# A change to a kernel

A Trainium2 kernel in raw Bass. Each change is traced through the code before it is run; then its result is given, and at the end why.

## The inputs

From the reference program:

~~~python
D_MODEL = 1024
BATCH = 1
SEQ = 1024
DEPTH = 2
N_MIXERS = 2
EXPAND = 2
D_INNER = EXPAND * D_MODEL
HEAD_SIZE = 64
N_HEADS = D_INNER // HEAD_SIZE
LORA_DECAY = 64
LORA_A = 64
LORA_V = 32
N_LERP = 6
CONV_WIDTH = 3
N_RWKV = (DEPTH + 1) // 2
N_CONV = DEPTH // 2
RMS_EPS = 1e-6
GN_EPS = 64e-5
L2_EPS = 1e-12
DEPTH_2 = 1
D_MIX = D_MODEL
ATT_HEADS = 8
ATT_HEAD_DIM = 64
ATT_WIDTH = ATT_HEADS * ATT_HEAD_DIM
KV_LATENT = 128
IDX_HEADS = 8
IDX_DIM = 32
TOPK_MAX = 256
Q_BLOCK = 128
SSM_WIDTH = D_MIX - ATT_WIDTH
GROUP_CH = 16
N_GROUPS = SSM_WIDTH // GROUP_CH
STATE = 64
DT_MIN = 0.001
DT_MAX = 0.1
LN_EPS = 1e-5
DEEPNORM_ALPHA = (2 * DEPTH_2) ** 0.25
DEEPNORM_BETA = (8 * DEPTH_2) ** -0.25
SPLITS = (ATT_WIDTH, KV_LATENT, IDX_HEADS * IDX_DIM, IDX_DIM, IDX_HEADS, ATT_WIDTH, SSM_WIDTH, SSM_WIDTH)
D_IN = sum(SPLITS)
_drawn_inputs = setup_inputs
def setup_inputs(seed=0):
    out = dict(first_inputs(seed))
    for name, value in second_inputs(seed + 1).items():
        if name != "x":
            out[name + "_2"] = value
    return out
def setup_inputs(seed=0):
    import zlib
    import numpy as np
    out = dict(_drawn_inputs(seed))
    spreads = {}
    factors = {'a_w1': 4.399,
     'a_w2': 4.371,
     'a_lnw': 4.951,
     'a_lnb': 4.961,
     'b_norm': 2.926,
     'final_norm': 2.872,
     'kv_norm_g_2': 8.0,
     'w_uk_2': 3.329,
     'w_uv_2': 2.762,
     'log_dt_2': 64.0,
     'a_re_2': 64.0,
     'a_im_2': 64.0,
     'b_re_2': 64.0,
     'b_im_2': 64.0,
     'c_re_2': 64.0,
     'c_im_2': 64.0,
     'b_glu_2': 64.0,
     'ln_b_2': 5.699}
    for name, (base, spread) in spreads.items():
        noise = np.random.default_rng([zlib.crc32(name.encode()), seed]).standard_normal(out[name].shape)
        drawn = base * np.exp(spread * noise) if base else spread * noise
        out[name] = __import__('jax').numpy.asarray(drawn.astype(out[name].dtype))
    for name, factor in factors.items():
        out[name] = (out[name] * factor).astype(out[name].dtype)
    return out
~~~

## The kernel

This version passes the check below. Parts that the changes do not touch are left out, as marked.

~~~python
import math
from contextlib import ExitStack
import concourse.bass as bass
from concourse import mybir
F32 = mybir.dt.float32
F32R = mybir.dt.float32r
ACT = mybir.ActivationFunctionType
ALU = mybir.AluOpType
P = 128
SEQ = 1024
D = 1024
DI = 2048
ND = D // P
NF = DI // P
HEAD = 64
HALF = 512
NHALF = SEQ // HALF
CH = 64
NCH = 4
# ... lines 20 to 23 left out
RMS_EPS = 1e-6
# ... lines 25 to 41 left out
    k.update((n, scratch[i]) for i, n in enumerate(("b16", "b32", "b64", "work")))
# ... lines 43 to 50 left out
        def select(t, compare, base, pattern, mult, fill, blocks=None):
# ... lines 52 to 69 left out
        step(nc.gpsimd.tensor_tensor(work[:, :], k["ident"][:, :], work[:, :], ALU.add))
        by_head("center", work)
        for name, base in (("upper_incl", 0), ("upper", -1)):
# ... lines 73 to 91 left out
def rwkv_block(nc, d, yd, base):
    with ExitStack() as ctx:
        def sb(name, shape, dt=F32):
            return ctx.enter_context(nc.sbuf_tensor("a_" + name, shape, dt))
        s = Semaphores(nc, "a_")
        bank = [ctx.enter_context(nc.psum_tensor(f"a_bank{i}", [P, HALF], F32)) for i in range(8)]
# ... lines 98 to 131 left out
        sc = {n: sb("sc_" + n, [P, NCH, CH]) for n in ("Arb", "Aak", "Ark", "M32", "M64")}
# ... lines 133 to 166 left out
                nc.tensor.transpose(bank[0][:, 0:nv], rows1[0:nv, :], k["ident"][0:nv, 0:nv]).then_inc(s["pg"], 1)
                nc.tensor.transpose(bank[1][:, 0:nd], rows2[0:nd, :], k["ident"][0:nd, 0:nd]).then_inc(s["cols"], 1)
# ... lines 169 to 209 left out
        with nc.Block() as block:
# ... lines 211 to 240 left out
            def _(pe):
                mm, ident = nc.tensor.matmul, k["ident"]
# ... lines 243 to 286 left out
                def gate(m, lo, hi):
                    if lo == 0:
                        pe.wait_ge(s["wg"], (m + 1) * 16)
                        pe.wait_ge(s["gs"], m + 1)
                    r = project(bank[2][:, 0:PASS], 3, lerp[m // NF % 2]["g"], lo, hi)
                    if hi == ND:
                        r.then_inc(s["pg"], 1)
# ... lines 294 to 343 left out
                def step(n, par, p, m, before):
# ... lines 345 to 379 left out
                    def fill(what, lo, hi):
# ... lines 381 to 505 left out
            def _(act):
# ... lines 507 to 548 left out
                def gate(m, e):
                    act.wait_ge(s["pg"], m + 2)
                    act.wait_ge(s["tail"], m + 1)
                    a(e["gs"][:, :], bank[2][:, 0:PASS], ACT.Tanh, scale=0.5).then_inc(s["tg"], 1)
# ... lines 553 to 660 left out
            def _(v):
                tt, ts, stt = nc.vector.tensor_tensor, nc.vector.tensor_scalar, nc.vector.scalar_tensor_tensor
# ... lines 663 to 724 left out
                def gate(m, e):
                    v.wait_ge(s["tg"], m + 1)
                    ts(e["gs"][:, :], e["gs"][:, :], 0.5, 0.5, ALU.mult, ALU.add).then_inc(s["sgg"], 1)
                    v.wait_ge(s["sgg"], m + 1)
                    tt(e["gs"][:, :], bank[2][:, 0:PASS], e["gs"][:, :], ALU.mult).then_inc(s["gs"], 1)
# ... lines 730 to 856 left out
def mix_block(nc, d, yd, xT, rs, base):
    with ExitStack() as ctx:
        def sb(name, shape, dt=F32):
            return ctx.enter_context(nc.sbuf_tensor("m_" + name, shape, dt))
        s = Semaphores(nc, "m_")
        bank = [ctx.enter_context(nc.psum_tensor(f"m_bank{i}", [P, HALF], F32)) for i in range(4)]
        wide = [ctx.enter_context(nc.psum_tensor(f"m_wide{i}", [P, HALF], F32)) for i in range(NHALF)]
# ... lines 864 to 868 left out
        slots = [two[:, 0, :], two[:, 1, :], sq[:, 0, :], sq[:, 1, :]]
# ... lines 870 to 904 left out
                        m = nc.tensor.matmul(wide[h][:, :], base["ones"][:, :], sq[:, h, :], start=(c == 0), stop=(c == ND - 1))
# ... lines 906 to 925 left out
                                r = nc.tensor.matmul(o[:, b * P:(b + 1) * P], resid[j % 2][:, h * (HALF // P) + b, :], base["ident"][:, :], start=False, stop=(b == HALF // P - 1))
# ... lines 927 to 985 left out
def conv_block(nc, d, xT, rs, base):
    with ExitStack() as ctx:
        def sb(name, shape, dt=F32):
            return ctx.enter_context(nc.sbuf_tensor("b_" + name, shape, dt))
        s = Semaphores(nc, "b_")
        bank = [ctx.enter_context(nc.psum_tensor(f"b_bank{i}", [P, HALF], F32)) for i in range(6)]
        wide = ctx.enter_context(nc.psum_tensor("b_wide", [P, SEQ], F32))
# ... lines 993 to 1000 left out
        acc, th, y = sb("acc", [P, HALF]), sb("th", [P, HALF]), sb("y", [P, HALF])
        ht = [sb(f"ht{i}", [P, HALF]) for i in range(2)]
        sq = [sb(f"sq{i}", [P, SEQ]) for i in range(2)]
        rows = sb("rows", [P, P])
# ... lines 1005 to 1023 left out
                    m = nc.tensor.matmul(wide[:, tokens(h)], base["ones"][:, :], sq[c % 2][:, tokens(h)], start=(c == 0), stop=(c == ND - 1))
# ... lines 1025 to 1038 left out
        with nc.Block() as block:
# ... lines 1040 to 1059 left out
                nc.tensor.transpose(bank[0][:, 0:nrow], rows[0:nrow, :], base["ident"][0:nrow, 0:nrow]).then_inc(s["cols"], 1)
                for i in range(4):
                    nc.tensor.transpose(bank[4][:, 0:nrow], rows[0:nrow, :], base["ident"][0:nrow, 0:nrow]).then_inc(s[f"p{i}"], 1)
                nc.tensor.transpose(bank[4][:, 0:nrow], rows[0:nrow, :], base["ident"][0:nrow, 0:nrow]).then_inc(s["pout"], 2)
# ... lines 1064 to 1143 left out
            def _(v):
                tt, ts, stt = nc.vector.tensor_tensor, nc.vector.tensor_scalar, nc.vector.scalar_tensor_tensor
# ... lines 1146 to 1163 left out
                def chunk(h, f, more):
# ... lines 1165 to 1177 left out
                    for q in (1, 2):
# ... lines 1179 to 1181 left out
                        stt(acc[:, :], cu[:, q:q + HALF], tap[:, q:q + 1], acc[:, :], ALU.mult, ALU.add).then_inc(s[f"tap{q}"], 1)
# ... lines 1183 to 1186 left out
                    tt(acc[:, :], bank[2][:, :], acc[:, :], ALU.mult).then_inc(s["out2"], 1)
                    if more:
                        low_weights(h, f + 1, 2)
                    v.wait_ge(s["th"], n + 1)
                    ts(th[:, :], th[:, :], 0.5, 0.5, ALU.mult, ALU.add).then_inc(s["sig"], 1)
                    v.wait_ge(s["sig"], n + 1)
                    tt(th[:, :], bank[3][:, :], th[:, :], ALU.mult).then_inc(s["out3"], 1)
                    v.wait_ge(s["out3"], n + 2)
                    v.wait_ge(s["yL"], n + 1)
                    tt(y[:, :], acc[:, :], th[:, :], ALU.mult).then_inc(s["y"], 1)
# ... lines 1197 to 1231 left out
SUB = 8
# ... lines 1233 to 1235 left out
AH, AD = 8, 64
IH, IDIM = 8, 32
TOPK = 256
NB = SEQ // P
# ... lines 1240 to 1242 left out
SSM = 512
LEAST = -3.4028234663852886e38
MASKED = -1e30
# ... lines 1246 to 1256 left out
B0 = TOPK // P
NI = NB - B0
GROUPS = ((2, 3), (4, 5), (6, 7))
UNIT = 2.0 ** 100
def keys(b):
    return (b + 1) * P
# ... lines 1263 to 1273 stand in the diff
        self.counted, self.updated = 0, 0
    def bit(self, v, g, i):
        nc, s, sel = self.nc, self.s, self.sel
        if self.updated:
            v.wait_ge(s["thr"], self.updated)
        for b in GROUPS[g]:
            col = slice(b - B0, b - B0 + 1)
            if self.counted >= 2:
                v.wait_ge(s["count"], self.counted - 1)
            nc.vector.tensor_scalar(self.junk[self.counted % 2][:, 0:keys(b)], score_of(sel, b), sel["thr"][:, col].bitcast(F32), None,
                                    ALU.is_ge, ALU.add, accum_out=sel["cnt"][:, col]).then_inc(s["count"], 1)
            self.counted += 1
        cols = slice(GROUPS[g][0] - B0, GROUPS[g][-1] - B0 + 1)
# ... lines 1287 to 1293 left out
def s5_block(nc, d, xT, base, mixed, latent, gate_a, sel):
    w_in = d["w_in_2"][0].rearrange("(k q) n -> q k n", q=P)
    with ExitStack() as outer:
        y2 = outer.enter_context(nc.sbuf_tensor("s_y2", [P, SUB, SSM], F32))
        with ExitStack() as ctx:
            def sb(name, shape, dt=F32):
                return ctx.enter_context(nc.sbuf_tensor("s_" + name, shape, dt))
# ... lines 1301 to 1313 left out
            def sp1(name, shape):
                return sub.enter_context(nc.sbuf_tensor("s_" + name, shape, F32))
            bank = [sub.enter_context(nc.psum_tensor(f"s_bank{i}", [P, HALF], F32)) for i in range(5)]
            wide = sub.enter_context(nc.psum_tensor("s_wide", [P, 2 * HALF], F32))
# ... lines 1318 to 1327 left out
            with nc.Block() as block:
# ... lines 1329 to 1349 left out
                def _(pe):
# ... lines 1351 to 1358 left out
                    for i, t in enumerate((ca, cb)):
                        for b in range(4):
                            m = nc.tensor.transpose(bank[2 + i][:, b * P:(b + 1) * P], t[:, b, :], base["ident"][:, :])
                        m.then_inc(s["cT"], 1)
                    pe.wait_ge(s["ldd"], 16)
                    nc.tensor.transpose(bank[4][0:GCH, 0:GRP], dr[:, :], base["ident"][0:GRP, 0:GRP]).then_inc(s["dT"], 1)
                    pe.wait_ge(s["pw"], 1)
                    for i in range(NK):
                        m = nc.tensor.transpose(wide[:, i * GRP:(i + 1) * GRP], pw[:, i, :], base["ident"][0:GRP, 0:GRP])
                    m.then_inc(s["aT"], 1)
                @block.scalar
                def _(act):
                    act.wait_ge(s["ld"], 80)
                    nc.scalar.activation(dt[:, :], dt[:, :], ACT.Exp).then_inc(s["dt"], 1)
# ... lines 1373 to 1381 left out
                def _(v):
                    ch = Chain(v, s["v"])
                    tt, ts, stt = nc.vector.tensor_tensor, nc.vector.tensor_scalar, nc.vector.scalar_tensor_tensor
# ... lines 1385 to 1443 left out
                    nc.vector.memset(nul[:, 1:2], 0.0).then_inc(s["proj_out"], 1)
                    nc.vector.memset(nul[:, 2:3], 0.0).then_inc(s["proj"], 3)
# ... lines 1446 to 1454 left out
            proj = ctx.enter_context(nc.psum_tensor("s_proj", [P, SEQ], F32))
# ... lines 1456 to 1460 left out
            with nc.Block() as block:
                @block.sync
                def _(sp):
                    with sp.Fori(0, GRP // GB) as gb:
                        for i, o in enumerate(PROJ):
                            sp.wait_ge(s["proj"], gb * len(PROJ) + i + 1)
                            sp.dma_start(wp[i][:, :, :], w_in[:, :, bass.ds(gb * P + o, P)]).then_inc(s[f"wp{i}"], 16)
                        sp.wait_ge(s["kl"], gb + 1)
                        for i in range(SUB):
                            sp.dma_start(t4[i * GCH:(i + 1) * GCH, :, (SUB - 1 - i) * GCH:], kl[:, :, 0:(i + 1) * GCH]).then_inc(s["t4"], 16)
                @block.tensor
                def _(pe):
                    def project(gb, i, lo, hi):
                        if lo == 0:
                            pe.wait_ge(s[f"wp{i}"], gb * 16 + 16)
                            pe.wait_ge(s["proj_out"], gb * len(PROJ) + i + 1)
                        for n in range(lo, hi):
                            c, hf = divmod(n, NHALF)
                            t = slice(hf * HALF, (hf + 1) * HALF)
                            m = nc.tensor.matmul(proj[:, t], wp[i][:, c, :], xT[:, c, t], start=(c == 0), stop=(c == ND - 1))
                        if hi == STEPS:
                            m.then_inc(s["proj"], 1)
                    STEPS = ND * NHALF
                    beside = [(1, 0, 5), (1, 5, 10), (1, 10, 16), (2, 0, 4), (2, 4, 8), (2, 8, 12), (2, 12, 16)]
                    with pe.Fori(0, GRP // GB) as gb:
# ... lines 1486 to 1489 left out
                            m = nc.tensor.transpose(turned[:, g * P:(g + 1) * P], u4[:, g, :, :].rearrange("p i c -> p (i c)"), base["ident"][:, :])
# ... lines 1491 to 1493 left out
                            m = nc.tensor.transpose(turned_b[:, g * P:(g + 1) * P], stb[:, g, :, :].rearrange("p i c -> p (i c)"), base["ident"][:, :])
# ... lines 1495 to 1513 left out
                        pe.wait_ge(s["t4"], (gb + 1) * 16 * SUB)
                        pe.wait_ge(s["x"], (gb + 1) * (LEVELS + 1))
                        for g in range(GB):
                            o = y_out[:, g * P:(g + 1) * P]
                            nc.tensor.matmul(o, us[:, g, :], t4[:, g, :], start=True, stop=False)
                            m = nc.tensor.matmul(o, xb[:, g, 0:NSUB], cm[:, g, 1:SUB + 1, :].rearrange("p i c -> p (i c)"), start=False, stop=True)
                        m.then_inc(s["y"], 1)
                @block.scalar
                def _(act):
                    with act.Fori(0, GRP // GB) as gb:
# ... lines 1524 to 1530 stand in the diff
                        def read_out(i):
                            act.wait_ge(s["proj"], gb * len(PROJ) + len(PROJ) + i + 1)
                            o = (latent, gate_a)[i - 1][:, bass.ds(gb, 1), :].rearrange("p o n -> p (o n)")
                            nc.scalar.activation(o, proj[:, :], ACT.Copy).then_inc(s["proj_out"], 1)
                        for l in range(LEVELS):
# ... lines 1536 to 1539 left out
                            for g in range(GB):
                                m = nc.scalar.activation(rt[l % 2][:, g, :], base["ident"][:, :], ACT.Copy, scale=a4[:, kr, g:g + 1])
# ... lines 1542 to 1546 left out
                def _(v):
                    tt, ts, stt = nc.vector.tensor_tensor, nc.vector.tensor_scalar, nc.vector.scalar_tensor_tensor
                    with v.Fori(0, GRP // GB) as gb:
# ... lines 1550 to 1552 left out
                        ts(u4[:, :, :, :], u2[:, :, bass.ds(gb * GB * GCH, GB * GCH)].rearrange("p i (g c) -> p g i c", c=GCH), 1.0, None, ALU.mult).then_inc(s["u4"], 1)
# ... lines 1554 to 1594 left out
        with ExitStack() as ctx:
            def sb(name, shape, dt=F32):
                return ctx.enter_context(nc.sbuf_tensor("g_" + name, shape, dt))
            s = Semaphores(nc, "g_")
            bank = [ctx.enter_context(nc.psum_tensor(f"g_bank{i}", [P, SEQ], F32)) for i in range(4)]
            NE = SSM // P
            yT = sb("yT", [P, NE, SEQ])
            wg = sb("wg", [P, NE, 2 * SSM])
            ws = sb("ws", [P, ND, SSM])
            rows = sb("rows", [2 * NE, P])
            bias = sb("bias", [P, 2 * NE])
            hbias = sb("hbias", [P, 2 * NE])
            g1 = [sb(f"g1{i}", [P, SSM]) for i in range(2)]
            th = sb("th", [P, SEQ])
            sg = sb("sg", [P, SEQ])
            kiT = sb("kiT", [P, SEQ])
            wi = sb("wi", [P, NB, IH])
            rl = sb("rl", [P, 4, HALF])
            qiT = latent[:, 1:3, :]
# ... lines 1614 to 1620 stand in the diff
            with nc.Block() as block:
# ... lines 1622 to 1627 stand in the diff
                    sp.dma_start(wg[:, :, :], d["w_glu_2"][0].rearrange("(k q) n -> q k n", q=P)).then_inc(s["wg"], 16)
                @block.gpsimd
                def _(pool):
                    for b in range(B0, NB):
                        pool.wait_ge(s["acc"], last_piece(b) + 1)
                        t = score_of(sel, b)[:, b * P:keys(b)]
                        nc.gpsimd.affine_select(out=t, in_=t, compare_op=ALU.is_ge, fill=LEAST / 2, base=0,
                                                pattern=[[-1, P]], channel_multiplier=1).then_inc(s["causal"], 1)
                @block.tensor
                def _(pe):
                    def gate(e, steps):
                        for n in steps:
                            k, hf = divmod(n, NHALF)
                            t = slice(hf * HALF, (hf + 1) * HALF)
                            m = nc.tensor.matmul(bank[2 + e % 2][:, t], ws[:, k, e * P:(e + 1) * P], xT[:, k, t], start=(k == 0), stop=(k == ND - 1))
                        if steps[-1] == ND * NHALF - 1:
                            m.then_inc(s["p2"], 1)
                    pe.wait_ge(s["rows"], 16)
                    nc.tensor.transpose(bank[3][:, 0:2 * NE], rows[:, :], base["ident"][0:2 * NE, 0:2 * NE]).then_inc(s["bT"], 1)
# ... lines 1647 to 1658 stand in the diff
                    for j in range(SUB):
                        for n in range(j * PER, (j + 1) * PER):
                            logits(n)
                        pe.wait_ge(s["gelu"], j + 1)
                        if j >= 2:
                            pe.wait_ge(s["yT"], j - 1)
# ... lines 1665 to 1679 stand in the diff
                                pe.wait_ge(s[("val", "out1")[i]], e)
                            for k in range(nk):
                                for hf in range(NHALF):
# ... lines 1683 to 1691 stand in the diff
                        b, h, t = pieces[n]
                        wide = t.stop - t.start
# ... lines 1694 to 1707 stand in the diff
                            relu(n)
                    for e in range(NE):
                        act.wait_ge(s["p1"], e + 1)
                        act.wait_ge(s["hbias"], 1)
                        if e:
                            act.wait_ge(s["out0"], e)
                        nc.scalar.activation(th[:, :], bank[1][:, :], ACT.Tanh, scale=0.5, bias=hbias[:, NE + e:NE + e + 1]).then_inc(s["out1"], 1)
# ... lines 1715 to 1717 left out
                        nc.scalar.activation(sg[:, :], bank[2 + e % 2][:, :], ACT.Tanh, scale=0.5).then_inc(s["tg"], 1)
                @block.vector
                def _(v):
                    tt, ts, stt = nc.vector.tensor_tensor, nc.vector.tensor_scalar, nc.vector.scalar_tensor_tensor
                    v.wait_ge(s["bT"], 1)
                    nc.vector.tensor_copy(bias[:, :], bank[3][:, 0:2 * NE]).then_inc(s["bias"], 1)
                    v.wait_ge(s["bias"], 1)
                    ts(hbias[:, :], bias[:, :], 0.5, None, ALU.mult).then_inc(s["hbias"], 1)
                    nc.vector.memset(sel["thr"][:, :], 0).then_inc(s["thr0"], 1)
# ... lines 1727 to 1732 stand in the diff
                        o, x, w = score_of(sel, b)[:, t], rl[:, n % 4, 0:t.stop - t.start], wi[:, b, h:h + 1]
                        v.wait_ge(s["rl"], n + 1)
# ... lines 1735 to 1741 stand in the diff
                    for j in range(SUB):
                        g = g1[j % 2][:, :]
                        v.wait_ge(s["sq"], j + 1)
                        ch(ts(g, g, GELU_C0 * GELU_C1, GELU_C0, ALU.mult, ALU.add))
# ... lines 1746 to 1748 left out
                        v.wait_ge(s["th"], j + 1)
                        ch(ts(g, g, 0.5, 0.5, ALU.mult, ALU.add))
                        tt(y2[:, j, :], y2[:, j, :], g, ALU.mult).then_inc(s["gelu"], 1)
                        for n in range(j * PER + PER // 2, (j + 1) * PER):
# ... lines 1753 to 1758 stand in the diff
                    for i in range(0, BITS_BEFORE):
                        search.bit(v, 0, i)
                    for e in range(NE):
                        v.wait_ge(s["out1"], e + 1)
                        ch(ts(th[:, :], th[:, :], 0.5, 0.5, ALU.mult, ALU.add))
                        v.wait_ge(s["p0"], e + 1)
                        stt(th[:, :], bank[0][:, :], bias[:, e:e + 1], th[:, :], ALU.add, ALU.mult).then_inc(s["val"], 1)
                        v.wait_ge(s["tg"], e + 1)
                        ch(ts(sg[:, :], sg[:, :], 0.5, 0.5, ALU.mult, ALU.add))
                        tt(sg[:, :], bank[2 + e % 2][:, :], sg[:, :], ALU.mult).then_inc(s["out2"], 1)
                        v.wait_ge(s["out2"], e + 1)
                        v.wait_ge(s["val"], e + 1)
                        tt(mixed[:, NE + e, :], th[:, :], sg[:, :], ALU.mult).then_inc(s["out0"], 1)
                        for g, i in BITS_AFTER[e]:
                            search.bit(v, g, i)
            s.give_back()
def attention_block(nc, d, xT, base, mixed, latent, gaT, sel):
    with ExitStack() as ctx:
        def sb(name, shape, dt=F32):
            return ctx.enter_context(nc.sbuf_tensor("t_" + name, shape, dt))
        s = Semaphores(nc, "t_")
        big = [ctx.enter_context(nc.psum_tensor(f"t_big{i}", [P, SEQ], F32)) for i in range(2)]
        tp = ctx.enter_context(nc.psum_tensor("t_tp", [P, SEQ], F32))
        po = [ctx.enter_context(nc.psum_tensor(f"t_po{i}", [P, HALF], F32)) for i in range(2)]
        NQ = AH * AD // P
# ... lines 1784 to 1790 stand in the diff
        with ExitStack() as sub:
            def sb2(name, shape, dt=F32):
# ... lines 1793 to 1819 stand in the diff
                        if h >= 2:
                            pe.wait_ge(s["ql"], h - 1)
                        for hf in range(NHALF):
# ... lines 1823 to 1837 stand in the diff
                    for k in range(NQ):
# ... lines 1839 to 1858 stand in the diff
                        v.wait_ge(s["tga"], k + 1)
                        ts(gt[k % 2][:, :], gt[k % 2][:, :], 0.5, 0.5, ALU.mult, ALU.add).then_inc(s["gas"], 1)
                        v.wait_ge(s["gas"], k + 1)
                        tt(gaT[:, k, :], gaT[:, k, :], gt[k % 2][:, :], ALU.mult).then_inc(s["ga"], 1)
        with ExitStack() as sub:
            def sb3(name, shape, dt=F32):
                return sub.enter_context(nc.sbuf_tensor("tb_" + name, shape, dt))
            same, upto = sb3("same", [P, SEQ]), sb3("upto", [P, SEQ])
            above, room = sb3("above", [P, NI]), sb3("room", [P, NI])
            mb = [sb3(f"mb{i}", [P, SEQ]) for i in range(2)]
            sm = [sb3(f"sm{i}", [P, SEQ]) for i in range(2)]
# ... lines 1870 to 1876 stand in the diff
            with nc.Block() as block:
                @block.tensor
                def _(pe):
                    def scores(k):
                        b, h = divmod(k, AH)
                        if k >= 2:
                            pe.wait_ge(s["sm"], k - 1)
                        for t in pieces(keys(b)):
                            m = nc.tensor.matmul(big[k % 2][:, t], ql[:, h, b * P:(b + 1) * P], cT[:, t], start=True, stop=True)
                        m.then_inc(s["sc"], 1)
                    def turn(k):
                        pe.wait_ge(s["exp"], k + 1)
# ... lines 1889 to 1891 left out
                            m = nc.tensor.transpose(tp[:, j * P:(j + 1) * P], sm[k % 2][:, j * P:(j + 1) * P], base["ident"][:, :])
# ... lines 1893 to 1900 left out
                    def expand(k):
# ... lines 1902 to 1905 left out
                        if h == 0 and b:
                            pe.wait_ge(s["mixed"], b)
                        nc.tensor.matmul(po[1][:, 0:AD], oT[k % 2][:, :], wuv[:, h, :], start=True, stop=True).then_inc(s["o"], 1)
                    def turn_heads(b):
                        pe.wait_ge(s["att"], (b + 1) * AH)
                        for j in range(NQ):
                            m = nc.tensor.transpose(po[1][:, j * P:(j + 1) * P], att[:, j * P:(j + 1) * P], base["ident"][:, :])
# ... lines 1913 to 1915 left out
                    for k in range(SLOTS):
                        b, h = divmod(k, AH)
# ... lines 1918 to 1926 left out
                    turn_heads(NB - 1)
                @block.scalar
                def _(act):
# ... lines 1930 to 1937 stand in the diff
                        act.wait_ge(s["o"], k + 1)
                        if h == 0 and b:
                            act.wait_ge(s["attT"], b)
                        nc.scalar.activation(att[:, h * AD:(h + 1) * AD], po[1][:, 0:AD], ACT.Copy, scale=den[:, h:h + 1]).then_inc(s["att"], 1)
                    softmax(0)
                    for k in range(SLOTS):
                        b, h = divmod(k, AH)
# ... lines 1945 to 1947 left out
                        nc.scalar.activation(pT[k % 2][:, 0:keys(b)], tp[:, 0:keys(b)], ACT.Copy).then_inc(s["pT"], 1)
# ... lines 1949 to 1955 left out
                        nc.scalar.activation(oT[k % 2][:, :], po[0][:, 0:P], ACT.Copy).then_inc(s["oT"], 1)
                    normalise(SLOTS - 1)
                @block.gpsimd
                def _(pool):
                    for b in range(B0):
# ... lines 1961 to 1967 stand in the diff
                    tt, ts, stt = nc.vector.tensor_tensor, nc.vector.tensor_scalar, nc.vector.scalar_tensor_tensor
                    ch = Chain(v, s["v"])
                    def softmax(k):
                        b, h = divmod(k, AH)
                        n = keys(b)
                        if b < B0:
                            v.wait_ge(s["causal"], b + 1)
                        v.wait_ge(s["sc"], k + 1)
                        if k >= 2:
# ... lines 1977 to 1986 stand in the diff
                        eq, up, out = same[:, 0:n], upto[:, 0:n], mb[b % 2][:, 0:n]
                        if h == AH - 4:
                            if search.updated:
                                v.wait_ge(s["thr"], search.updated)
                            ch(ts(up, sc, t, None, ALU.is_gt, ALU.add, accum_out=above[:, i:i + 1]))
                            ts(room[:, i:i + 1], above[:, i:i + 1], -UNIT, TOPK * UNIT, ALU.mult, ALU.add)
                            ch(ts(eq, sc, t, UNIT, ALU.is_equal, ALU.mult))
                        if h == AH - 3:
# ... lines 1995 to 2002 stand in the diff
                        nc.vector.reciprocal(den[:, h:h + 1], den[:, h:h + 1]).then_inc(s["rden"], 1)
                    def gate(b):
                        v.wait_ge(s["attT"], b + 1)
                        tt(mixed[:, 0:NQ, b * P:(b + 1) * P], po[1][:, :].rearrange("p (j t) -> p j t", t=P), gaT[:, :, b * P:(b + 1) * P], ALU.mult).then_inc(s["mixed"], 1)
                    softmax(0)
                    for k in range(SLOTS):
                        b, h = divmod(k, AH)
                        if k + 1 < SLOTS and h < AH - 1:
                            softmax(k + 1)
                        if h == 1 and b:
                            gate(b - 1)
                        if k < len(BITS_1):
                            search.bit(v, 1, BITS_1[k])
                        if 0 <= k - SLOT_2 < 32:
# ... lines 2017 to 2026 left out
def output_block(nc, d, xT, base, mixed, out):
    with ExitStack() as ctx:
        def sb(name, shape, dt=F32):
            return ctx.enter_context(nc.sbuf_tensor("o_" + name, shape, dt))
        s = Semaphores(nc, "o_")
        bank = [ctx.enter_context(nc.psum_tensor(f"o_bank{i}", [P, D], F32)) for i in range(2)]
# ... lines 2033 to 2038 left out
        with nc.Block() as block:
            @block.sync
            def _(sp):
# ... lines 2042 to 2048 left out
                for i in range(2):
                    sp.wait_ge(s[f"out{i}"], 16 * NB // 2)
# ... lines 2051 to 2067 left out
            def _(act):
                for b in range(NB):
# ... lines 2070 to 2074 left out
                    nc.scalar.activation(r[b % 2][:, :], bank[b % 2][:, :], ACT.Copy, accum_out=q[:, 0:1]).then_inc(s["r"], 1)
                    act.wait_ge(s["nmu"], b + 1)
                    nc.scalar.activation(sq[:, :], r[b % 2][:, :], ACT.Square, bias=q[:, 1:2], accum_out=q[:, 2:3]).then_inc(s["var"], 1)
                    act.wait_ge(s["veps"], b + 1)
                    nc.scalar.activation(q[:, 3:4], q[:, 2:3], ACT.Sqrt).then_inc(s["std"], 1)
            @block.vector
            def _(v):
                tt, ts, stt = nc.vector.tensor_tensor, nc.vector.tensor_scalar, nc.vector.scalar_tensor_tensor
                ts(ai[:, :], base["ident"][:, :], ALPHA, None, ALU.mult).then_inc(s["ai"], 1)
# ... lines 2084 to 2097 left out
def rwkv_conv_hybrid_program(nc, d, out):
    yd = nc.dram_tensor("rwkv_out", (DI, SEQ), F32, kind="Internal").ap()
    with ExitStack() as ctx:
        base = {n: ctx.enter_context(nc.sbuf_tensor("base_" + n, [P, P], F32)) for n in ("ident", "ones")}
        rwkv_block(nc, d, yd, base)
        xT = ctx.enter_context(nc.sbuf_tensor("xT", [P, ND, SEQ], F32))
        with nc.sbuf_tensor("rs", [P, SEQ], F32) as rs:
# ... lines 2105 to 2109 left out
        mixed = ctx.enter_context(nc.sbuf_tensor("mixed", [P, ND, SEQ], F32))
        latent, gate_a = (ctx.enter_context(nc.sbuf_tensor(n, [P, AH * AD // P, SEQ], F32)) for n in ("latent", "gate_a"))
# ... lines 2112 to 2133 left out
~~~

## The check

Each version is built for the chip and then run in the instruction-level simulator with its race detector on. The run must end, and the outputs must be finite and agree with the reference within bounds. A version can fail by a data race, a semaphore race, a deadlock, NaN or inf, wrong values, a read of memory that it has not written, or a refusal by the build. The simulator fills memory that was never written with NaN and refuses most reads of bytes that still belong to an earlier tile.

## Change 1, to the kernel above

~~~diff
--- before.py
+++ after.py
@@ -1263,11 +1263,11 @@
 def score_of(sel, b):
     first = sum(keys(i) for i in range(B0, b))
     return sel["score"][:, first:first + keys(b)]
-BITS_BEFORE = 8
-BITS_AFTER = ([(0, i) for i in range(8, 23)], [(0, i) for i in range(23, 32)] + [(1, i) for i in range(0, 4)], [(1, i) for i in range(4, 10)], [])
-BITS_PRELIM = range(10, 16)
-BITS_1 = range(16, 32)
-SLOT_2 = 12
+BITS_BEFORE = 16
+BITS_AFTER = ([(0, i) for i in range(16, 32)], [(1, i) for i in range(0, 10)], [(1, i) for i in range(10, 20)], [])
+BITS_PRELIM = range(20, 26)
+BITS_1 = range(26, 32)
+SLOT_2 = 3
 class Search:
     def __init__(self, nc, s, sel, junk):
         self.nc, self.s, self.sel, self.junk = nc, s, sel, junk
@@ -1524,7 +1524,7 @@
                         act.wait_ge(s["usT"], gb + 1)
                         nc.scalar.activation(us[:, :, :].rearrange("p g c -> p (g c)"), turned[:, :], ACT.Copy).then_inc(s["us"], 1)
                         act.wait_ge(s["proj"], gb * len(PROJ) + len(PROJ) + 1)
-                        nc.scalar.activation(mixed[:, bass.ds(gb, 1), :].rearrange("p o n -> p (o n)"), proj[:, :], ACT.Copy, scale=AD ** -0.5).then_inc(s["proj_out"], 1)
+                        nc.scalar.activation(mixed[:, bass.ds(gb, 1), :].rearrange("p o n -> p (o n)"), proj[:, :], ACT.Copy, scale=-(AD ** -0.5)).then_inc(s["proj_out"], 1)
                         act.wait_ge(s["bmT"], gb + 1)
                         nc.scalar.activation(bm[:, :, :].rearrange("p g c -> p (g c)"), turned_b[:, :], ACT.Copy).then_inc(s["usbm"], 1)
                         act.wait_ge(s["a4"], gb + 1)
@@ -1614,7 +1614,9 @@
             def halves(b):
                 parts = 1 if keys(b) <= HALF else 2
                 return [slice(i * keys(b) // parts, (i + 1) * keys(b) // parts) for i in range(parts)]
-            pieces = [(b, h, t) for b in range(B0, NB) for h in range(IH) for t in halves(b)]
+            pieces = [(b, half * 4 + r, t) for b in range(B0, NB) for half in range(2) for t in halves(b) for r in range(4)]
+            slots = [bank[i][:, o:o + HALF] for i, o in ((2, 0), (2, HALF), (3, 0), (3, HALF), (0, HALF), (1, HALF))]
+            kvg = sb("kvg", [P, 1])
             PER = len(pieces) // SUB
             def last_piece(b):
                 return max(n for n, piece in enumerate(pieces) if piece[0] == b)
@@ -1622,6 +1624,7 @@
                 @block.sync
                 def _(sp):
                     sp.dma_start(rows[:, :], d["b_glu_2"][0].rearrange("(r c) -> r c", c=P)).then_inc(s["rows"], 16)
+                    sp.dma_start(kvg[:, :], d["kv_norm_g_2"][0].rearrange("(c o) -> c o", o=1)).then_inc(s["kvg"], 16)
                     for r in range(P // IDIM):
                         sp.dma_start(kiT[r * IDIM:(r + 1) * IDIM, :], latent[0:IDIM, 3, :]).then_inc(s["kiT"], 16)
                     sp.dma_start(ws[:, :, :], w_in[:, :, OFF_GS:OFF_GS + SSM]).then_inc(s["ws"], 16)
@@ -1647,12 +1650,19 @@
                     for b in range(NB):
                         m = nc.tensor.transpose(bank[1][:, b * P:(b + 1) * P], latent[:, 3, b * P:(b + 1) * P], base["ident"][:, :])
                     m.then_inc(s["pwi"], 1)
+                    pe.wait_ge(s["csq"], 1)
+                    for hf in range(NHALF):
+                        t = slice(hf * HALF, (hf + 1) * HALF)
+                        m = nc.tensor.matmul(bank[0][:, t], base["ones"][:, :], th[:, t], start=True, stop=True)
+                    m.then_inc(s["css"], 1)
                     def logits(n):
                         b, h, t = pieces[n]
-                        if n >= 2:
-                            pe.wait_ge(s["rl"], n - 1)
+                        if n >= len(slots):
+                            pe.wait_ge(s["rl"], n - len(slots) + 1)
+                        if n == 4:
+                            pe.wait_ge(s["cms"], 1)
                         rows = slice((h % 4) * IDIM, (h % 4 + 1) * IDIM)
-                        nc.tensor.matmul(bank[n % 2][:, HALF:HALF + t.stop - t.start], qiT[rows, h // 4, b * P:(b + 1) * P], kiT[rows, t], start=True, stop=True).then_inc(s["logit"], 1)
+                        nc.tensor.matmul(slots[n % len(slots)][:, 0:t.stop - t.start], qiT[rows, h // 4, b * P:(b + 1) * P], kiT[rows, t], start=True, stop=True).then_inc(s["logit"], 1)
                     pe.wait_ge(s["qi"], 1)
                     pe.wait_ge(s["kiT"], 16 * (P // IDIM))
                     pe.wait_ge(s["wi"], 1)
@@ -1665,15 +1675,11 @@
                         for e in range(NE):
                             m = nc.tensor.transpose(bank[j % 2][:, e * P:(e + 1) * P], y2[:, j, e * P:(e + 1) * P], base["ident"][:, :])
                         m.then_inc(s["yTp"], 1)
-                        if j == 0:
-                            pe.wait_ge(s["ws"], 16)
-                        if j == SUB // 2:
-                            pe.wait_ge(s["bias"], 1)
-                        gate(j // (SUB // 2), range(j % 4 * 4, j % 4 * 4 + 4))
-                    pe.wait_ge(s["wg"], 16)
                     pe.wait_ge(s["yT"], SUB)
                     pe.wait_ge(s["rl"], len(pieces))
-                    pe.wait_ge(s["bias"], 1)
+                    pe.wait_ge(s["ws"], 16)
+                    gate(0, range(ND * NHALF))
+                    pe.wait_ge(s["wg"], 16)
                     for e in range(NE):
                         for i, (w, rhs, nk, o) in enumerate(((wg, yT, NE, 0), (wg, yT, NE, SSM))):
                             if e:
@@ -1683,9 +1689,10 @@
                                     t = slice(hf * HALF, (hf + 1) * HALF)
                                     m = nc.tensor.matmul(bank[i][:, t], w[:, k, o + e * P:o + (e + 1) * P], rhs[:, k, t], start=(k == 0), stop=(k == nk - 1))
                             m.then_inc(s[f"p{i}"], 1)
-                        if e + 2 < NE:
-                            pe.wait_ge(s["out2"], e + 1)
-                            gate(e + 2, range(ND * NHALF))
+                        if e + 1 < NE:
+                            if e:
+                                pe.wait_ge(s["out2"], e)
+                            gate(e + 1, range(ND * NHALF))
                 @block.scalar
                 def _(act):
                     def relu(n):
@@ -1694,14 +1701,18 @@
                         act.wait_ge(s["logit"], n + 1)
                         if n >= 4:
                             act.wait_ge(s["acc"], n - 3)
-                        nc.scalar.activation(rl[:, n % 4, 0:wide], bank[n % 2][:, HALF:HALF + wide], ACT.Relu).then_inc(s["rl"], 1)
+                        nc.scalar.activation(rl[:, n % 4, 0:wide], slots[n % len(slots)][:, 0:wide], ACT.Relu).then_inc(s["rl"], 1)
                     nc.scalar.activation(qiT, qiT, ACT.Copy, scale=IDIM ** -0.5).then_inc(s["qi"], 1)
+                    nc.scalar.activation(th[:, :], latent[:, 0, :], ACT.Square).then_inc(s["csq"], 1)
                     for j in range(SUB):
                         if j >= 2:
                             act.wait_ge(s["gelu"], j - 1)
                         nc.scalar.activation(g1[j % 2][:, :], y2[:, j, :], ACT.Square).then_inc(s["sq"], 1)
                         for n in range(j * PER, j * PER + PER // 2):
                             relu(n)
+                        if j == 0:
+                            act.wait_ge(s["cms"], 1)
+                            nc.scalar.activation(sg[:, :], sg[:, :], ACT.Sqrt).then_inc(s["crms"], 1)
                         act.wait_ge(s["arg"], j + 1)
                         nc.scalar.activation(g1[j % 2][:, :], g1[j % 2][:, :], ACT.Tanh).then_inc(s["th"], 1)
                         for n in range(j * PER + PER // 2, (j + 1) * PER):
@@ -1727,6 +1738,8 @@
                     v.wait_ge(s["pwi"], 1)
                     ts(wi[:, :, :], bank[1][:, :].rearrange("p (b n) -> p b n", n=P)[:, :, OFF_WI - OFF_KI:OFF_WI - OFF_KI + IH], IH ** -0.5, None, ALU.mult).then_inc(s["wi"], 1)
                     v.wait_ge(s["wi"], 1)
+                    v.wait_ge(s["css"], 1)
+                    ts(sg[:, :], bank[0][:, :], 1.0 / P, RMS_EPS, ALU.mult, ALU.add).then_inc(s["cms"], 1)
                     ch = Chain(v, s["v"])
                     def weigh(n):
                         b, h, t = pieces[n]
@@ -1735,7 +1748,7 @@
                         if h == 0:
                             ts(o, x, w, None, ALU.mult).then_inc(s["acc"], 1)
                         else:
-                            before = n - len(halves(b)) + 1
+                            before = pieces.index((b, h - 1, t)) + 1
                             v.wait_ge(s["acc"], before)
                             stt(o, x, w, o, ALU.mult, ALU.add).then_inc(s["acc"], 1)
                     search = Search(nc, s, sel, [rl[:, 2 * i:2 * i + 2, :].rearrange("p a n -> p (a n)") for i in range(2)])
@@ -1753,6 +1766,11 @@
                             weigh(n)
                         v.wait_ge(s["yTp"], j + 1)
                         nc.vector.tensor_copy(yT[:, :, j::SUB], bank[j % 2][:, 0:SSM].rearrange("p (e c) -> p e c", c=P)).then_inc(s["yT"], 1)
+                        if j == 0:
+                            v.wait_ge(s["crms"], 1)
+                            v.wait_ge(s["kvg"], 16)
+                            ch(nc.vector.reciprocal(sg[:, :], sg[:, :]))
+                            stt(latent[:, 0, :], latent[:, 0, :], kvg[:, 0:1], sg[:, :], ALU.mult, ALU.mult).then_inc(s["cT"], 1)
                     v.wait_ge(s["acc"], len(pieces))
                     v.wait_ge(s["thr0"], 1)
                     v.wait_ge(s["causal"], NI)
@@ -1784,7 +1802,7 @@
         qT = mixed[:, 0:NQ, :]
         junk = [sb(f"junk{i}", [P, SEQ]) for i in range(2)]
         search = Search(nc, s, sel, junk)
-        cT = sb("cT", [P, SEQ])
+        cT = latent[:, 0, :]
         ck = sb("ck", [P, NB, P])
         ql = sb("ql", [P, AH, SEQ])
         wuv = sb("wuv", [P, AH, AD])
@@ -1793,27 +1811,21 @@
                 return sub.enter_context(nc.sbuf_tensor("tp_" + name, shape, dt))
             wuk = sb2("wuk", [P, AH, AD])
             wukT = sb2("wukT", [P, AH // 2, P])
-            kvg = sb2("kvg", [P, 1])
-            rs = sb2("rs", [P, SEQ])
-            sg = sb2("sg", [P, SEQ])
             gt = [sb2(f"gt{i}", [P, SEQ]) for i in range(2)]
             with nc.Block() as block:
                 @block.sync
                 def _(sp):
                     sp.dma_start(wuk[:, :, :], d["w_uk_2"][0].rearrange("h c e -> c h e")).then_inc(s["wuk"], 16)
                     sp.dma_start(wuv[:, :, :], d["w_uv_2"][0].rearrange("h c e -> c h e")).then_inc(s["wuv"], 16)
-                    sp.dma_start(kvg[:, :], d["kv_norm_g_2"][0].rearrange("(c o) -> c o", o=1)).then_inc(s["kvg"], 16)
                 @block.tensor
                 def _(pe):
+                    for b in range(NB):
+                        m = nc.tensor.transpose(tp[:, b * P:(b + 1) * P], cT[:, b * P:(b + 1) * P], base["ident"][:, :])
+                    m.then_inc(s["pck"], 1)
                     pe.wait_ge(s["wuk"], 16)
                     for h in range(AH // 2):
                         m = nc.tensor.transpose(po[1][:, h * P:(h + 1) * P], wuk[:, 2 * h:2 * h + 2, :].rearrange("p a b -> p (a b)"), base["ident"][:, :])
                     m.then_inc(s["pwuk"], 1)
-                    pe.wait_ge(s["csq"], 1)
-                    for hf in range(NHALF):
-                        t = slice(hf * HALF, (hf + 1) * HALF)
-                        m = nc.tensor.matmul(tp[:, t], base["ones"][:, :], sg[:, t], start=True, stop=True)
-                    m.then_inc(s["css"], 1)
                     pe.wait_ge(s["wukT"], 1)
                     for h in range(AH):
                         r = slice((h % 2) * AD, (h % 2 + 1) * AD)
@@ -1823,15 +1835,10 @@
                             t = slice(hf * HALF, (hf + 1) * HALF)
                             m = nc.tensor.matmul(big[h % 2][:, t], wukT[r, h // 2, :], qT[r, h // 2, t], start=True, stop=True)
                         m.then_inc(s["pql"], 1)
-                    pe.wait_ge(s["cT"], 1)
-                    for b in range(NB):
-                        m = nc.tensor.transpose(tp[:, b * P:(b + 1) * P], cT[:, b * P:(b + 1) * P], base["ident"][:, :])
-                    m.then_inc(s["pck"], 1)
                 @block.scalar
                 def _(act):
-                    nc.scalar.activation(sg[:, :], latent[:, 0, :], ACT.Square).then_inc(s["csq"], 1)
-                    act.wait_ge(s["cms"], 1)
-                    nc.scalar.activation(rs[:, :], rs[:, :], ACT.Sqrt).then_inc(s["crms"], 1)
+                    act.wait_ge(s["pck"], 1)
+                    nc.scalar.activation(ck[:, :, :].rearrange("p b c -> p (b c)"), tp[:, :], ACT.Copy).then_inc(s["ck"], 1)
                     for h in range(AH):
                         act.wait_ge(s["pql"], h + 1)
                         nc.scalar.activation(ql[:, h, :], big[h % 2][:, :], ACT.Copy).then_inc(s["ql"], 1)
@@ -1839,20 +1846,11 @@
                         if k >= 2:
                             act.wait_ge(s["ga"], k - 1)
                         nc.scalar.activation(gt[k % 2][:, :], gaT[:, k, :], ACT.Tanh, scale=0.5).then_inc(s["tga"], 1)
-                    act.wait_ge(s["pck"], 1)
-                    nc.scalar.activation(ck[:, :, :].rearrange("p b c -> p (b c)"), tp[:, :], ACT.Copy).then_inc(s["ck"], 1)
                 @block.vector
                 def _(v):
                     tt, ts, stt = nc.vector.tensor_tensor, nc.vector.tensor_scalar, nc.vector.scalar_tensor_tensor
                     v.wait_ge(s["pwuk"], 1)
                     nc.vector.tensor_copy(wukT[:, :, :].rearrange("p a b -> p (a b)"), po[1][:, :]).then_inc(s["wukT"], 1)
-                    v.wait_ge(s["css"], 1)
-                    ts(rs[:, :], tp[:, :], 1.0 / P, RMS_EPS, ALU.mult, ALU.add).then_inc(s["cms"], 1)
-                    v.wait_ge(s["crms"], 1)
-                    nc.vector.reciprocal(rs[:, :], rs[:, :]).then_inc(s["crs"], 1)
-                    v.wait_ge(s["crs"], 1)
-                    v.wait_ge(s["kvg"], 16)
-                    stt(cT[:, :], latent[:, 0, :], kvg[:, 0:1], rs[:, :], ALU.mult, ALU.mult).then_inc(s["cT"], 1)
                     for i in BITS_PRELIM:
                         search.bit(v, 1, i)
                     for k in range(NQ):
@@ -1870,7 +1868,7 @@
             pT = [sb3(f"pT{i}", [P, SEQ]) for i in range(2)]
             oT = [sb3(f"oT{i}", [P, P]) for i in range(2)]
             att = sb3("att", [P, AH * AD])
-            mx, nmx, den = (sb3(n, [P, AH]) for n in ("mx", "nmx", "den"))
+            nmx, den = (sb3(n, [P, AH]) for n in ("nmx", "den"))
             SLOTS = NB * AH
             def pieces(n):
                 return [slice(a, min(a + HALF, n)) for a in range(0, n, HALF)]
@@ -1930,8 +1928,8 @@
                     def softmax(k):
                         b, h = divmod(k, AH)
                         p = sm[k % 2][:, 0:keys(b)]
-                        act.wait_ge(s["nmx"], k + 1)
-                        nc.scalar.activation(p, p, ACT.Exp, bias=nmx[:, h:h + 1], accum_out=den[:, h:h + 1]).then_inc(s["exp"], 1)
+                        act.wait_ge(s["sm"], k + 1)
+                        nc.scalar.activation(p, p, ACT.Exp, scale=-1.0, bias=nmx[:, h:h + 1], accum_out=den[:, h:h + 1]).then_inc(s["exp"], 1)
                     def normalise(k):
                         b, h = divmod(k, AH)
                         act.wait_ge(s["rden"], k + 1)
@@ -1961,7 +1959,7 @@
                         nc.gpsimd.memset(mb[b][:, 0:keys(b)], 0.0).then_inc(s["mb0"], 1)
                         pool.wait_ge(s["mb0"], b + 1)
                         t = mb[b][:, b * P:keys(b)]
-                        nc.gpsimd.affine_select(out=t, in_=t, compare_op=ALU.is_ge, fill=MASKED, base=0,
+                        nc.gpsimd.affine_select(out=t, in_=t, compare_op=ALU.is_ge, fill=UNIT, base=0,
                                                 pattern=[[-1, P]], channel_multiplier=1).then_inc(s["causal"], 1)
                 @block.vector
                 def _(v):
@@ -1977,10 +1975,8 @@
                             v.wait_ge(s["tr"], k - 1)
                         if k >= 3:
                             v.wait_ge(s["rden"], k - 2)
-                        nc.vector.tensor_tensor_reduce(out=sm[k % 2][:, 0:n], in0=big[k % 2][:, 0:n], in1=mb[b % 2][:, 0:n], scale=1.0, scalar=LEAST,
-                                                       op0=ALU.add, op1=ALU.max, accum_out=mx[:, h:h + 1]).then_inc(s["sm"], 1)
-                        v.wait_ge(s["sm"], k + 1)
-                        ts(nmx[:, h:h + 1], mx[:, h:h + 1], -1.0, None, ALU.mult).then_inc(s["nmx"], 1)
+                        nc.vector.tensor_tensor_reduce(out=sm[k % 2][:, 0:n], in0=big[k % 2][:, 0:n], in1=mb[b % 2][:, 0:n], scale=1.0, scalar=-LEAST,
+                                                       op0=ALU.add, op1=ALU.min, accum_out=nmx[:, h:h + 1]).then_inc(s["sm"], 1)
                     def choose(b, h):
                         n, i = keys(b), b - B0
                         sc, t = score_of(sel, b), sel["thr"][:, i:i + 1].bitcast(F32)
@@ -1995,8 +1991,8 @@
                             ch(nc.vector.tensor_tensor_scan(up, eq, eq, 0.0, ALU.add, ALU.bypass))
                             ch(stt(eq, up, room[:, i:i + 1], eq, ALU.is_le, ALU.mult))
                         if h == AH - 2:
-                            ch(ts(out, sc, t, -UNIT, ALU.is_le, ALU.mult))
-                            ch(tt(out, out, eq, ALU.add))
+                            ch(ts(out, sc, t, UNIT, ALU.is_le, ALU.mult))
+                            ch(tt(out, out, eq, ALU.subtract))
                     def invert(k):
                         b, h = divmod(k, AH)
                         v.wait_ge(s["exp"], k + 1)
~~~

### Trace

1. The hunks, in order.
 - Search constants: group 0 bits 0-15 then 16-31; group 1 bits 0-9, 10-19, prelim 20-25, then 26-31; `SLOT_2` 12 to 3.
 - s5 projection: q in `mixed` gets a negative scale.
 - g_ setup: new order of `pieces`, six PSUM `slots`, new `kvg` [P,1] and its DMA.
 - g_ PE: a `css` matmul into bank[0], `logits` on slots, gate(0) after the j loop, gate(e+1) inside the e loop.
 - g_ Act: Square into `th`, relu from slots, Sqrt on `sg`.
 - g_ Vector: `cms`, `before` by index, reciprocal and `cT` into latent[:, 0, :].
 - Attention: `cT` is a latent slice; the norm is removed; `pck`/`ck` move first.
 - Softmax: min in place of max, `mx` gone, Exp with scale -1; masks are positive `UNIT`.

2. Pieces. Blocks 2 and 3 have keys 384 and 512, one part each; blocks 4 to 7 have two. The total is 8·(1+1+2·4)=80, so `PER`=10, as before. Widths are 384, 512, 320, 384, 448, 512, none above 512. Block 4 starts at n=16: t0 with h 0-3 at 16-19, t1 at 20-23, t0 with h 4-7 at 24-27. Is the accumulation still ordered? n=17: index 16, wait acc≥17. n=24 (h=4): index 19, wait acc≥20, with 24 already issued. Each (b,h,t) is unique, and h ascends for every t, so h==0 initialises first. `last_piece(4)` = 31, after both halves.

3. Slots. bank[2] lo/hi, bank[3] lo/hi, bank[0] hi, bank[1] hi are six separate 2 KiB banks. First uses:
 - n=0,1 hit bank[2], untouched before.
 - n=2 hits bank[3] lo, holding the `bT` result. PE waits `wi`≥1; Vector waited `bias`≥1 before issuing `wi`. Ordered.
 - n=4 hits bank[0] hi, read by the `cms` instruction: `if n == 4: pe.wait_ge(s["cms"], 1)`.
 - n=5 hits bank[1] hi, read by the `wi` instruction: covered.
 Reuse: n=6 waits rl≥1 (relu 0), n=45 waits rl≥40 (relu 39), n=79 waits rl≥74 (relu 73). All match n-6.

4. Row tiles. `rows` selects a 32-row strip by h%4, and neighbouring pieces now use different strips. The Trainium skill's PSUM page says different row tiles may not write one bank at once. Any six consecutive pieces use six different banks, and reuse waits for a relu of the older result. The y transposes use bank[0]/bank[1] lo, which no logits slot covers. Closed.

5. The y transposes at j=0 write bank[0] lo, which `cms` also read. PE passed the `cms` wait at n=4 in the same j. For j≥2 `pe.wait_ge(s["yT"], j - 1)` covers the copy of j-2.

6. Can the ring lock? Act issues `qi` then `csq`; PE needs only `csq` for `css`; Vector then gives `cms`. PE at j=0 issues logits 0-9; logits(9) waits rl≥4, and relu 0-3 need no `acc`. relu(4) waits acc≥1, given by weigh(0). The placement of the first-half weighs (1746-1748) is left out and unchanged. Act then waits `cms`, already given, runs Sqrt, waits `arg`, gives `th`. Relus 5-9 follow, then Vector reaches `yTp`≥1 after `gelu` 1 and takes `crms`, already issued. At j=1 logits(19) waits rl≥14; relu(13) waits acc≥10, given by weigh(9) in j=0. At j=7 logits(79) waits rl≥74; relu(73) waits acc≥70, finished in j=6. No cycle.

7. `th` and `sg` are borrowed. Square writes all of `th`; `css` reads it after `csq`. Act's next write of `th`, at e=0, follows Act's own `cms` wait, and `cms` followed `css`. `sg`: Vector writes, Act Sqrt after `cms`, Vector reciprocal after `crms`, chained, then stt reads. Act's tanh into `sg` comes after its waits for `arg` and `p1`; `p1` needs PE past `yT`≥8, a Vector increment far behind the stt in Vector's in-order queue, with chained waits between. The ScalarE/VectorE queues are strict FIFO by the PSUM page. Closed.

8. latent[:, 0, :] is overwritten. Its only g_ reader is the Square; Vector waited `css`, which followed `csq`. qiT is latent 1:3, kiT and wi come from latent 3: disjoint. `kvg` is loaded by its own DMA and waited at 16 before the stt. The stt operands are all SBUF from partition 0, fp32.

9. Space in g_: ident+ones 1024, xT and mixed 65536, latent, gate_a, y2, yT, wg, ws 98304, rows 512, biases 64, g1 8192/2=4096, th, sg, kiT 12288, wi 256, rl 8192, score 4224·4=16896. The sum is 207168, plus `thr`, `cnt` and `flip` at 72 and `kvg` 4. The usable space is about 208 KiB. It fits by over 5 KiB; attention only shrinks.

10. Gates. gate(0) writes both halves of bank[2] after rl≥80 and ws≥16. e=0 writes bank[0] and bank[1] after yT≥8 and rl≥80; wg is waited. gate(1) uses bank[3] with no out2 wait; its last readers were relus, covered. e=1: out2≥1, gate(2) on bank[2], whose tanh was waited through `tg` before out2. e=2: out2≥2, gate(3) on bank[3]. `p2` rises 1,2,3,4. At e=1 the wait for `val` 1 and `out1` 1 is met from e=0, and out2 1 needs p2 1, issued earlier. No deadlock.

11. Search. Group 0: 16+16. Group 1: 10+10+6+6=32, in order. Junk in g_ is the `rl` pairs, 1024 wide, after acc≥80; groups 0 and 1 need at most 768. Attention k=0..5 runs bits 26-31; group 2 runs k=3..34. Block 4 is first attended at k=32 and block 6 at k=48; even a choose one block ahead from h=4 starts at k=28 and k=44, after 5 and 34. The shared slots 3-5 touch different columns; `bit` waits on `thr` and `choose` too.

12. Attention prologue. Who orders `cT` for PE's first transposes? It was written in the previous Block; the removed Square read latent there with no wait either, but that alone proves nothing. The gate_a tanh, qT matmuls and now cT all depend on the Block boundary, whose code is left out; the latent write also sits at j=0, ahead of the `yT`≥8, `p1` and `out0` chains, so it is finished long before. Act copies `tp` after `pck`; no later writer of `tp` exists in this Block. PE needs nothing from `ck` in this Block. The removed `cms`, `crs` and `kvg` waits go with their increments.

13. Signs. q negated gives big = -score. Minimum with start `-LEAST`, the finite fp32 maximum, gives -max(score) in `nmx`. Exp(-1·p + nmx) = exp(score - max). A masked entry adds 2^100, so Exp gets about -1.27e30 and gives 0. In blocks 0 and 1 the diagonal of each causal row is unmasked, so the minimum is real. Choose: (sc≤t)·UNIT minus eq gives 0 for a kept tie, UNIT for a dropped tie or lower score, 0 above. The causal fill LEAST/2 falls below t. Consistent; `mixed` q has no other printed use.

14. Does dropping the `nmx` step lose an order? The accumulator output and `sm` come from one instruction whose increment Act waits for. Column h is rewritten at k+8, after rden≥k+6, which implies exp k has finished. Vector's choose writes stay chained before softmax reads them, and PE still waits `sm` before reusing `big`. Whether unseen lines name `nmx` cannot be told.

15. No fault stands. The riskiest new access is the logits write at n=4 over bank[0], which the sum of squares still occupies; `pe.wait_ge(s["cms"], 1)` closes it. The next is reuse of `sg` and latent 0, closed by `css`, `crms` and the yT chain. The forecast is a pass.

Verdict before the run: it passes the check (chance of passing: 87 in 100).

### Result

The version failed with a data race.

~~~text
RaceCondition: Single-core race (core 0)
READ(t_wuv) without proper synchronization with prior op WRITE(t_wuv) that updates t_wuv to 16, but this READ only waited on t_wuv >= 0 since its last clear or decrement (243 increments before that are not counted). The prior op is SDMA packets on HWDGE queue of SP (qSPDynamicHW) engines 0,1,2,3,4,5,6,7,8,9,10,11,12,13,14,15 (#734 on engine 0).
Prior Instruction I-45278 :  SP DMACopy out=[dt.float32@t_wuv_set:[[512, 128], [64, 8], [1, 64]]] in=[dt.float32@in_w_uv_2_set:[[64, 128], [8192, 8], [1, 64]]] queue=qSPDynamicHW mode=Copy oob_is_err=True cce_op=AluOpType.bypass single_packet=False ant_dge_precooked=True  update:S[t_wuv]+=16
Current Instruction I-45444 :  PE Matmult wait:S[t_oT]>=1 out=[dt.float32@t_po1_set:[[512, 128], [1, 64]]] in=[dt.float32@t_wuv_set:[[512, 128], [1, 64]], dt.float32@tb_oT0_set:[[128, 128], [1, 128]]] start_tensor_calc=True stop_tensor_calc=True tile_size=(128, 128) tile_position=(0, 0)  update:S[t_o]++1
~~~

## Trying a fix

The message says that PE Matmult I-45444, `expand`'s product with `wuv[:, h, :]`, reads bytes DMA I-45278 writes; that write brings t_wuv to 16, while the READ has waited on t_wuv only to 0. No printed line waits for `s["wuv"]`. Before the change SP issued `wuk`, `wuv`, `kvg`; Vector waited `kvg` at 16 before giving `cT`, and PE waited `cT`. Each engine's semaphore write follows its earlier writes, so a `kvg` count from all 16 engines likely covered `wuv` too. Removing that DMA and `v.wait_ge(s["kvg"], 16)` set off the race; `wuk` comes earlier and cannot cover `wuv`. PE can be given its own wait for 16. After the `pql` loop it precedes every `expand`. The other printed loads here and in `g_` have waits.

~~~diff
--- before.py
+++ after.py
@@ -1836,4 +1836,5 @@
                             m = nc.tensor.matmul(big[h % 2][:, t], wukT[r, h // 2, :], qT[r, h // 2, t], start=True, stop=True)
                         m.then_inc(s["pql"], 1)
+                    pe.wait_ge(s["wuv"], 16)
                 @block.scalar
                 def _(act):
~~~

One DMA adds 16 to `wuv`, so PE's wait at 16 means that all its engines have landed, and every later `expand` follows in PE's stream. SP issues the load without a wait, so no deadlock can come of it, and no space or semaphore is added. What remains is a second fault hidden in the later attention slots, such as the changed search schedule or the minimum-based softmax, whose printed order and signs hold. Chance of passing: 87 in 100.

The patched version passed the check.

The run confirms that PE's own wait closes the race on `wuv`, and the check then reports no other fault; nothing was run on a chip. It is a cure and keeps the whole change. The order needs the wait only before the first `expand`, so the end of the prologue is earlier than it has to be. That the removed `kvg` wait gave the order rests on the rule for each engine's semaphore write and was not tested alone.

## Why change 1 failed

The Trainium skill's DMA page decides the case: an engine's semaphore increment lands only after that SDMA engine's earlier writes, and only the full 16 says that all data has landed. A later load on the same queue can therefore vouch for an earlier one when it uses all the engines of the earlier one. By the page's rule for the engine count, the 128-partition `kvg` load uses 16, as `wuv` does. That, through `cT`, is likely what protected `expand` before the change.

On a chip the missing order is real, because the page makes the full increment the proof of landing. The prologue's work probably outlasts the transfer, so harm is uncertain; not run.

The trace in hindsight. Step 12 went wrong. It closed the removed code with "the removed `cms`, `crs` and `kvg` waits go with their increments". That pairs each wait only with its own semaphore. It did not ask what else `v.wait_ge(s["kvg"], 16)` ordered, and `wuv` is named in no step. Step 15's "No fault stands" is false for the same reason.

The diff prints the `wuv` load directly above the deleted `kvg` load. The prologue shows `pe.wait_ge(s["wuk"], 16)` but none for `wuv`, and `expand` reads `wuv[:, h, :]`. Listing the remaining SP loads and seeking a wait for each would have raised the question.

The same step leaned on the Block boundary for compute writes, where every writer sits in an engine's queue. A DMA outlives its issue, and the message shows that the boundary alone did not order this one.

In step 9 the term "8192/2=4096" for `g1` is a slip in wording: two buffers of 512 fp32 are 4096 bytes. The total of 207168 is right.

To carry over. When a change moves or deletes a DMA or its wait, list every earlier DMA that the wait may have covered. Check that the first reader of each one on an HWDGE queue, such as SP's here, still follows a wait for the full count, either of that DMA or of a later one on the same queue that uses all of its engines, even across a Block boundary.
